# A change to a kernel

A Trainium2 kernel in Tile for eight cores. Each change is traced through the code before it is run; then its result is given, and at the end why.

## The inputs

From the reference program:

~~~python
D_MODEL = 1024
BATCH = 1
SEQ = 256
DEPTH = 1
CHUNK = 64
SG_BLOCK = 128
A_WIDTH = 1024
A_GROUPS = 8
A_GROUP_DIM = A_WIDTH // A_GROUPS
B_WIDTH = 1024
B_GROUPS = 8
CONV_WIDTH = 3
D_FF = 4 * D_MODEL
N_BRANCHES = 2
EPS = 1e-6
IN_COLS = 2 * A_WIDTH + 3 * B_WIDTH + N_BRANCHES * D_MODEL
DEPTH_2 = 2
Q_BLOCK = 128
ROPE_THETA = 500000.0
NORM_EPS = 1e-6
N_MIXERS = 2
DA_HEADS = 8
DA_HEAD_DIM = D_MODEL // (2 * DA_HEADS)
DA_ROT = DA_HEAD_DIM // 4
MLA_HEADS = 16
MLA_Q_RANK = 384
MLA_KV_RANK = 256
MLA_NOPE = 64
MLA_ROPE = 32
MLA_V = 64
FFN_HIDDEN = 2816
N_DA_LAYERS = (DEPTH_2 + N_MIXERS - 1) // N_MIXERS
N_MLA_LAYERS = DEPTH_2 // N_MIXERS
_drawn_inputs = setup_float32
def setup_float32(seed=0):
    out = dict(first_inputs(seed))
    for name, value in second_inputs(seed + 1).items():
        if name != "x":
            out[name + "_2"] = value
    return out
def setup_float32(seed=0):
    import zlib
    import numpy as np
    out = dict(_drawn_inputs(seed))
    spreads = {}
    factors = {'b_gate': 8.0,
     'attn_norm_g_2': 5.714,
     'ffn_norm_g_2': 7.228,
     'da_lam_q1_2': 8.0,
     'da_lam_k1_2': 3.233,
     'da_lam_q2_2': 2.768,
     'da_subln_g_2': 7.923,
     'mla_q_norm_g_2': 25.026,
     'mla_kv_norm_g_2': 30.852,
     'ffn_conv_b_2': 6.789,
     'final_norm_g_2': 32.211}
    for name, (base, spread) in spreads.items():
        noise = np.random.default_rng([zlib.crc32(name.encode()), seed]).standard_normal(out[name].shape)
        drawn = base * np.exp(spread * noise) if base else spread * noise
        out[name] = __import__('jax').numpy.asarray(drawn.astype(out[name].dtype))
    for name, factor in factors.items():
        out[name] = (out[name] * factor).astype(out[name].dtype)
    return out
def setup_inputs():
    return {k: jnp.asarray(v).astype(jnp.bfloat16) for k, v in setup_float32(0).items()}
~~~

## The kernel

This version passes the check below. Parts that the changes do not touch are left out, as marked.

~~~python
import numpy as np
from concourse import mybir
import concourse.bass as bass
AF = mybir.ActivationFunctionType
ALU = mybir.AluOpType
AX = mybir.AxisListType
BF = mybir.dt.bfloat16
F32 = mybir.dt.float32
HF = mybir.dt.float16
CORES = ("core_a", "core_b", "hbm")
EPS = 1e-6
JO = (0, 128, 224)
T = 128
H = (0, 1)
def input_shard_spec():
    col = (None, None, CORES)
    return {
        "norm_v_g": (None, CORES),
        "w_s": (None, CORES, None, None),
        "b_s": (None, CORES, None),
        "conv_w": col,
        "w_proj_a": col,
# ... lines 23 to 37 left out
def _rope(theta, rot):
    inv = theta ** (-np.arange(0, rot, 2, dtype=np.float32) / np.float32(rot))
    ang = np.arange(256, dtype=np.float32)[:, None] * inv[None, :]
    return np.cos(ang).astype(np.float32), np.sin(ang).astype(np.float32)
def kernel(tc, ins, outs):
# ... lines 43 to 45 left out
    V, A, PE, G = nc.vector, nc.scalar, nc.tensor, nc.gpsimd
# ... lines 47 to 49 left out
    def halves(c, s):
        c2 = np.concatenate([c, c], 1)
        s2 = np.concatenate([-s, s], 1)
        t = np.concatenate([c2, s2], 1)
        return t.reshape(2, 128, -1).transpose(1, 0, 2)
# ... lines 55 to 62 left out
    NCONST = consts.shape[1]
# ... lines 64 to 66 left out
    NSEM = 66
    ET = mybir.EngineType
    ORDERED = {ET.PE, ET.DVE, ET.Activation, ET.Pool, ET.SP}
    with (
        tc.sbuf_pool(name="wts", bufs=1) as wp,
        tc.sbuf_pool(name="act", bufs=1) as ap,
        tc.sbuf_pool(name="tmp", bufs=2) as tp,
        tc.psum_pool(name="ps", bufs=1) as pp,
    ):
        pid = nc.sync.partition_id()
        def mm_ps(shape, dt=F32, tag="mm", bufs=6):
            return pp.tile(shape, dt, name=tag, tag=tag, bufs=bufs)
        def tr_ps(shape):
            return pp.tile(shape, BF, name="tr", tag="tr", bufs=2)
        sync = mybir.DependencyInfo(mybir.DependencyClass.Sync, mybir.DependencyReason.DATA)
        paced = []
        def dma(dst, src, after=None, window=None):
            d = nc.sync.dma_start(out=dst, in_=src)
            if after is not None:
                tc.add_manual_dep(d.ins, after.ins.name, sync, reason="load behind the exchanges")
            if window:
                if len(paced) >= window:
                    tc.add_manual_dep(d.ins, paced[-window].ins.name, sync, reason="few loads in flight")
                paced.append(d)
            return d
        xh = []
        for h in H:
            t = tp.tile([128, 1024], BF, name=f"x{h}", tag="k2", bufs=4)
            dma(t[:], ins["x"][0, h * T:(h + 1) * T, :])
            xh.append(t)
        ck = ap.tile([128, NCONST], F32, name="ck")
        gB = tp.tile([128, 1024], BF, name="gB", tag="k2", bufs=4)
        dma(gB[:], ins["norm_mix_g"][0].partition_broadcast(128))
        dma(ck[:, 0:128], consts_d[:, 0:128])
        win = wp.tile([128, 7, 8, 128], BF, name="win", tag="regA")
        win_src = ins["w_in"][0].rearrange("(k p) (g c) -> p k g c", p=128, g=7)
        def load_win(g):
            dma(win[:, g], win_src[:, :, g, bass.ds(pid * 128, 128)], window=3)
# ... lines 105 to 107 left out
        smA = ap.tile([32, 128], BF, name="smA")
        V.memset(smA[:], 0.0)
        def rows(lo, n, src):
            dma(smA[lo:lo + n, :], src)
# ... lines 112 to 123 left out
        ws_sb = wp.tile([128, 128], BF, name="ws_sb")
        dma(ws_sb[:], ins["w_s"][0, 0])
        bs_b = ap.tile([128, 128], BF, name="bs_b")
        dma(bs_b[:], ins["b_s"][0, 0].partition_broadcast(128))
        load_win(0)
        xs_tok = ap.tile([128, 2, 128], BF, name="xs_tok")
# ... lines 130 to 132 left out
        def load_sq(name, **kw):
            t = wp.tile([128, 8, 128], BF, name=name)
            dma(t[:], ins[name][0].rearrange("(p k) c -> p k c", k=8), **kw)
            return t
# ... lines 137 to 139 left out
        def load_ff1(after):
            w = wp.tile([128, 8, 512], BF, name="wff1", tag="regB")
            s = ins["w_ff1"][0].rearrange("(k p) c -> p k c", p=128)
            for i in range(4):
                dma(w[:, 2 * i:2 * i + 2], s[:, 2 * i:2 * i + 2], after=after, window=2)
            return w
        def load_ff2(after):
            w = wp.tile([128, 4, 1024], BF, name="wff2", tag="regC")
            s = ins["w_ff2"][0].rearrange("(k p) c -> p k c", p=128)
            for i in range(4):
                dma(w[:, i], s[:, i], after=after, window=2)
            return w
        def load_qkv(after):
            w = wp.tile([128, 8, 384], BF, name="wqkv")
            s = ins["da_w_qkv_2"][0].rearrange("(k p) (g c) -> p k g c", p=128, g=3)
            for g in range(3):
                for k in range(0, 8, 4):
                    dma(w[:, k:k + 4, g * 128:(g + 1) * 128], s[:, k:k + 4, g, bass.ds(pid * 128, 128)], after=after, window=2)
            return w
        lamt = ap.tile([1, 4, 64], BF, name="lamt")
        smB = ap.tile([32, 384], BF, name="smB")
        V.memset(smB[:], 0.0)
        cbr = ap.tile([1, 4, 384], BF, name="cbr")
        G.memset(cbr[:], 0.0)
        def load_small(after):
            for i, n in enumerate(["da_lam_q1_2", "da_lam_k1_2", "da_lam_q2_2", "da_lam_k2_2"]):
                dma(lamt[:, i, :], ins[n], after=after)
            dma(ck[:, 128:NCONST], consts_d[:, 128:NCONST], after=after)
            cw_src = ins["ffn_conv_w_2"].rearrange("l t (g c) -> (l t g) c", g=2)
            cb_src = ins["ffn_conv_b_2"].rearrange("l (g c) -> (l g) c", g=2)
            for d0, s0, n in ((0, 0, 256), (288, 256, 96)):
                dma(smB[0:12, d0:d0 + n], cw_src[:, bass.ds(pid * 352 + s0, n)], after=after)
                dma(cbr[:, :, d0:d0 + n], cb_src[:, bass.ds(pid * 352 + s0, n)].unsqueeze(0), after=after)
            dma(oneh[:], oneh_d[bass.ds(pid, 1), :, :].rearrange("a p j -> p (a j)"), after=after)
        oneh = ap.tile([128, 8], F32, name="oneh")
        wup, wdn = [], []
        def load_up(l, after):
            u = wp.tile([128, 8, 2, 352], BF, name=f"wup{l}", tag="regB" if l else "regA")
            s = ins["ffn_w_up_2"][l].rearrange("(k p) (g c) -> p k g c", p=128, g=2)
            for g in range(2):
                for k in range(0, 8, 2):
                    dma(u[:, k:k + 2, g, :], s[:, k:k + 2, g, bass.ds(pid * 352, 352)], after=after, window=2)
            wup.append(u)
        def load_dn(l, after):
            d = wp.tile([128, 3, 1024], BF, name=f"wdn{l}", tag="regC" if l else "regD")
            for k, o in enumerate(JO):
                dma(d[:, k, :], ins["ffn_w_down_2"][l, o:o + 128, :], after=after, window=2)
            wdn.append(d)
        def load_mla(after):
            wmi = wp.tile([128, 8, 128], BF, name="wmi")
            s = ins["mla_w_in_2"][0].rearrange("(k p) c -> p k c", p=128)
            off = nc.s_assert_within(pid * 128 - (pid >= 5) * (pid * 128 - 544), 0, 544)
            dma(wmi[:], s[:, :, bass.ds(off, 128)], after=after, window=2)
            wuq = wp.tile([128, 3, 192], BF, name="wuq")
            dma(wuq[:], ins["mla_w_uq_2"][0].rearrange("(k p) c -> p k c", p=128), after=after, window=2)
            wukv = wp.tile([128, 2, 256], BF, name="wukv")
            dma(wukv[:], ins["mla_w_ukv_2"][0].rearrange("(k p) c -> p k c", p=128), after=after, window=2)
            return wmi, wuq, wukv
        id_f = ck[:, 0:128]
        id_b = ap.tile([128, 128], BF, name="id_b")
        V.tensor_copy(out=id_b[:], in_=id_f)
        rope_d = ck[:, 128:192].rearrange("p (h j) -> p h j", h=2)
        rope_m = ck[:, 192:320].rearrange("p (h j) -> p h j", h=2)
        ones_f = ap.tile([128, 128], F32, name="ones_f")
        V.memset(ones_f[:], 1.0)
        ocol = ap.tile([128, 1], F32, name="ocol")
        V.memset(ocol[:], 1.0 / 1024)
        ocol1 = ap.tile([128, 1], F32, name="ocol1")
        V.memset(ocol1[:], 1.0)
        orow = ap.tile([1, 128], BF, name="orow")
        V.memset(orow[:], 1.0)
        mhalf = ap.tile([128, 2], F32, name="mhalf")
        V.memset(mhalf[:], -0.5)
        def rsq(dst, src, eps=None):
            n = dst.shape[-1]
            if eps is not None:
                V.tensor_scalar(out=src, in0=src, scalar1=eps, scalar2=None, op0=ALU.add)
            G.tensor_tensor(out=dst, in0=src, in1=mhalf[:, 0:n], op=ALU.pow)
        maskq = ap.tile([1, 128], BF, name="maskq")
        V.memset(maskq[:], 0.0)
        V.memset(maskq[:, 0:64], 1.0)
        maskk = ap.tile([1, 256], BF, name="maskk")
# ... lines 222 to 225 left out
        sc = ap.tile([128, 32], F32, name="sc")
        V.tensor_copy(out=sc[:], in_=ps[:])
        col = lambda i: sc[:, i:i + 1]
        hb = ap.tile([128, 2], F32, name="hb")
        V.tensor_scalar(out=hb[:], in0=sc[:, 12:14], scalar1=0.5, scalar2=None, op0=ALU.mult)
        gffh = ap.tile([128, 1], F32, name="gffh")
        V.tensor_scalar(out=gffh[:], in0=col(14), scalar1=0.5, scalar2=None, op0=ALU.mult)
        gsub = ap.tile([128, 1], F32, name="gsub")
        V.tensor_scalar(out=gsub[:], in0=col(20), scalar1=0.8, scalar2=None, op0=ALU.mult)
        g2 = ap.tile([128, 1], F32, name="g2")
        V.tensor_mul(g2[:], col(15), col(26))
        epsc = ap.tile([128, 2], F32, name="epsc")
        V.memset(epsc[:], 0.0)
        V.memset(epsc[:, 0:1], EPS / 8)
        wsT = ap.tile([128, 128], BF, name="wsT")
        ps = tr_ps([128, 128])
        PE.transpose(ps[:], ws_sb[:], id_b[:])
        V.tensor_copy(out=wsT[:], in_=ps[:])
# ... lines 244 to 246 left out
        def new_x(i):
            xfp[i] = ap.tile([128, 256], F32, name=f"xf{i}", tag="xf", bufs=2)
            xgp[i] = ap.tile([128, 256], F32, name=f"xgp{i}", tag="xgp", bufs=2)
        new_x(0)
        GI = {1: 14, 2: 15, 3: 17, 4: 16, 5: 18, 6: 19}
# ... lines 252 to 254 left out
        V.tensor_copy(out=xfp[0][:], in_=ps[:])
# ... lines 256 to 258 left out
        def rbuf(name, shape, dt=BF):
            t = ap.tile(shape, dt, name=name)
            shared.append(t)
            return t
# ... lines 263 to 270 left out
        with tc.collective(replica_groups=groups, shared_outs=[t[:] for t in shared], sems=NSEM) as cc, tc.manual_schedule(engines=ORDERED):
            free = list(cc.sems)
            def send(dst, src, **kw):
                sem = free.pop()
                inc = cc.remote_dma_broadcast_einops(dst[:], src, remote_sem=sem, **kw)
                cc.wait_inc(sem, inc, acquire=[dst[:]])
            def ag(dst, src):
                send(dst, src, repeat="R p f -> S p R f")
            def ag_mix(dst, src):
                send(dst, src, repeat="R (q k) f -> S (R q) k f", sizes={"k": 8})
            def ag_col(dst, src):
                send(dst, src, repeat="R p f -> S p (R f)")
            def a2a(dst, src):
                send(dst, src, rearrange="R p S f -> S p R f")
            hs = lambda h: slice(h * T, (h + 1) * T)
            def ftile(name, shape=(128, T), dt=F32, **kw):
                return tp.tile(list(shape), dt, name=name, **kw)
            def proj8(w, acts, n=T, m=128, tok=False):
                p = mm_ps([m, n])
                last = len(acts) - 1
                for i, x in enumerate(acts):
                    for k in range(8):
                        l, r = (x[:, k, :], w(k)) if tok else (w(k), x[:, k, :])
                        PE.matmul(p[:], l, r, start=i == 0 and k == 0, stop=i == last and k == 7)
                return p
            def bcast(r):
                dg = ftile("dg")
                V.tensor_scalar(out=dg[:], in0=id_f, scalar1=r, scalar2=None, op0=ALU.mult)
                p = mm_ps([128, T])
                PE.matmul(p[:], ones_f[:], dg[:], start=True, stop=True)
                return p
            def x2norm1(h):
                ms = tp.tile([128, 2], F32, name="ms2")
                V.reduce_sum(ms[:], smallc["x2"][h][:].rearrange("p (r f) -> p f r", f=2), axis=AX.X)
                V.scalar_tensor_tensor(out=ms[:, 1:2], in0=ms[:, 0:1], scalar=EPS, in1=ms[:, 1:2], op0=ALU.mult, op1=ALU.add)
                r = tp.tile([128, 2], F32, name="r2")
                rsq(r[:], ms[:])
                return r
            def x2norm2(h, r):
                p = bcast(r[:, 0:1])
                xn = xfp[2][:, hs(h)]
                V.tensor_mul(xn, p[:], xn)
                G.tensor_scalar(out=xgp[2][:, hs(h)], in0=xn, scalar1=col(GI[3]), scalar2=None, op0=ALU.mult)
            def rcol(cols_t):
                ms = tp.tile([128, 1], F32, name="ms")
                V.reduce_sum(ms[:], cols_t[:], axis=AX.X)
                r = tp.tile([128, 1], F32, name="r")
                rsq(r[:], ms[:])
                return r, ms
            def rbcast(cols_t):
                r, _ = rcol(cols_t)
                p = bcast(r[:])
                rb = ftile("rb")
                A.copy(out=rb[:], in_=p[:])
                return rb
            def reduce8(srcs):
                p = mm_ps([128, T])
                idn = id_b
                last = len(srcs) - 1
                for i, src in enumerate(srcs):
                    for r in range(8):
                        PE.matmul(p[:], idn[:], src[:, r, :], start=i == 0 and r == 0, stop=i == last and r == 7)
                return p
            def partials(name, h, w, nk, zs, dt):
                two = len(zs) == 2
                part = tp.tile([128, 8, T], dt, name="part", tag="k2", bufs=4)
                if two:
                    plo = tp.tile([128, 8, T], dt, name="plo", tag="k2", bufs=4)
                for q in range(2):
                    p = mm_ps([128, 4, T])
                    for s4 in range(4):
                        s_ = q * 4 + s4
                        for i, z in enumerate(zs):
                            for k in range(nk):
                                PE.matmul(p[:, s4, :], w[:, k, s_ * 128:(s_ + 1) * 128], z[:, k, :], start=i == 0 and k == 0, stop=i == len(zs) - 1 and k == nk - 1)
                    qs = slice(q * 4, q * 4 + 4)
                    if q == 0 or two:
                        ev = A.copy(out=part[:, qs, :], in_=p[:])
                    else:
                        ev = V.tensor_copy(out=part[:, qs, :], in_=p[:])
                    if two:
                        V.tensor_sub(plo[:, qs, :], p[:], part[:, qs, :])
                a2a(big[name][h], part[:])
                if two:
                    a2a(low[name][h], plo[:])
                return ev
            late = {}
            def late_setup():
                lp = tp.tile([1, 2, 64], F32, name="lp")
                V.tensor_mul(lp[:, 0, :], lamt[:, 0, :], lamt[:, 1, :])
                V.tensor_mul(lp[:, 1, :], lamt[:, 2, :], lamt[:, 3, :])
                ls = ap.tile([1, 2], F32, name="ls")
                V.reduce_sum(ls[:], lp[:], axis=AX.X)
                le = ap.tile([1, 2], F32, name="le")
                A.activation(out=le[:], in_=ls[:], func=AF.Exp)
                lm = ap.tile([1, 1], F32, name="lm")
                V.scalar_tensor_tensor(out=lm[:], in0=le[:, 1:2], scalar=-0.2, in1=le[:, 0:1], op0=ALU.add, op1=ALU.subtract)
                ps = mm_ps([128, 1])
                PE.matmul(ps[:], ones_f[0:1, :], lm[:], start=True, stop=True)
                nlam = ap.tile([128, 1], F32, name="nlam")
                V.tensor_copy(out=nlam[:], in_=ps[:])
                ps = tr_ps([128, 3, 32])
                for j in range(3):
                    PE.transpose(ps[:, j, :], smB[:, j * 128:(j + 1) * 128], id_b[0:32, 0:32])
                cvc = ap.tile([128, 3, 32], F32, name="cvc")
                V.tensor_copy(out=cvc[:], in_=ps[:])
                V.tensor_scalar(out=cvc[:, :, 1:32:2], in0=cvc[:, :, 1:32:2], scalar1=0.5, scalar2=None, op0=ALU.mult)
                for l in range(2):
                    V.tensor_scalar(out=cbr[:, 2 * l + 1, :], in0=cbr[:, 2 * l + 1, :], scalar1=0.5, scalar2=None, op0=ALU.mult)
                gsel = tp.tile([128, 8], F32, name="gsel")
                V.tensor_copy(out=gsel[:], in_=oneh[:])
                V.tensor_mul(gsel[:, 0:5], oneh[:, 0:5], sc[:, 21:26])
                gm = ap.tile([128, 1], F32, name="gm")
                V.reduce_sum(gm[:], gsel[:], axis=AX.X)
                cvp = ap.tile([128, 36], BF, name="cvp")
                V.tensor_copy(
                    out=cvp[:].rearrange("p (l g j t) -> p l g j t", l=2, g=2, j=3),
                    in_=cvc[:, :, 0:12].rearrange("p j (l t g) -> p l g j t", l=2, t=3),
                )
                late.update(nlam=nlam, cvp=cvp, gm=gm)
            def fdiag(l, lo, hi):
                if lo == 0:
                    late[l] = ap.tile([128, 18, 128], BF, name=f"fd{l}", tag="fd", bufs=1)
                V.tensor_mul(
                    late[l][:, lo:hi, :],
                    id_b[:].unsqueeze(1).to_broadcast([128, hi - lo, 128]),
                    late["cvp"][:, l * 18 + lo:l * 18 + hi].unsqueeze(2).to_broadcast([128, hi - lo, 128]),
                )
            hT = wp.tile([128, 2, 2, 8, T], BF, name="hT", tag="regD")
            junk = tp.tile([128, 1024], BF, name="junk", tag="k2", bufs=4)
            early = ap.tile([128, 8, T], F32, name="early", tag="fd", bufs=1)
            zc = ap.tile([128, 258], F32, name="zc")
            V.memset(zc[:, 0:2], 0.0)
            both = lambda n, h: [big[n][h], low[n][h]]
            W = {}
            kT = ap.tile([128, 256], F32, name="kT", tag="kT")
            vv = ap.tile([128, 2, 128], F32, name="vv")
            r0s = []
            for h in H:
                ss = tp.tile([128, 1], F32, name="ss")
                A.activation(out=junk[:], in_=xh[h][:], func=AF.Square, scale=1.0 / 32, accum_out=ss[:])
                r0 = tp.tile([128, 1], F32, name="r0")
                rsq(r0[:], ss[:], EPS)
                r0s.append(r0)
            def stats(i, h, sqs):
                if i == 2:
                    pr = mm_ps([128, 2])
                    PE.matmul(pr[:, 0:1], sqs[0][:], ocol[:], start=True, stop=True)
                    PE.matmul(pr[:, 1:2], sqs[1][:], ocol[:], start=True, stop=True)
                    cw = tp.tile([128, 2], F32, name="cw2")
                    V.tensor_add(cw[:], pr[:], epsc[:])
                else:
                    pr = mm_ps([128, 1])
                    PE.matmul(pr[:], sqs[0][:], ocol[:], start=True, stop=True)
                    cw = tp.tile([128, 1], F32, name="cw")
                    V.tensor_scalar(out=cw[:], in0=pr[:], scalar1=EPS / 8, scalar2=None, op0=ALU.add)
                ag_col(smallc[f"x{i}"][h], cw[:])
                if i < 6 and i != 2:
                    G.tensor_scalar(out=xgp[i][:, hs(h)], in0=xfp[i][:, hs(h)], scalar1=g2[:] if i == 1 else col(GI[i + 1]), scalar2=None, op0=ALU.mult)
            def xstage(i, h, p, g_ap, coef):
                if i not in xfp:
                    new_x(i)
                if i == 2:
                    pz = ftile("pz")
                    V.tensor_mul(pz[:], p[:], rb2[h][:])
                    p = pz
                xg = ftile("xg", dt=BF)
                ev = V.scalar_tensor_tensor(out=xg[:], in0=p[:], scalar=g_ap, in1=xgp[i - 1][:, hs(h)], op0=ALU.mult, op1=ALU.add)
                ag(big[f"x{i}"][h], xg[:])
                xn = xfp[i][:, hs(h)]
                V.scalar_tensor_tensor(out=xn, in0=p[:], scalar=coef, in1=xfp[i - 1][:, hs(h)], op0=ALU.mult, op1=ALU.add)
                sq = ftile("sq")
                A.activation(out=sq[:], in_=xn, func=AF.Square)
                if i < 5:
                    xt = ftile("xt")
                    V.scalar_tensor_tensor(out=xt[:], in0=p[:], scalar=g_ap, in1=xg[:], op0=ALU.mult, op1=ALU.subtract)
                    xl = ftile("xl", dt=BF)
                    ev = V.tensor_add(xl[:], xt[:], xgp[i - 1][:, hs(h)])
                    ag(low[f"x{i}"][h], xl[:])
                if i != 2:
                    return [sq], ev
                V.tensor_scalar(out=xn, in0=xn, scalar1=col(26), scalar2=None, op0=ALU.mult)
                sq2 = ftile("sq2")
                A.activation(out=sq2[:], in_=xn, func=AF.Square)
                return [sq, sq2], ev
            rb2 = {}
            kTm = None
            vm = None
            def stream(h):
                for q in range(2):
                    hx = tp.tile([128, 512], F32, name="hx", tag="hx", bufs=2)
                    V.scalar_tensor_tensor(out=hx[:], in0=xh[h][:, q * 512:(q + 1) * 512], scalar=r0s[h][:], in1=gB[:, q * 512:(q + 1) * 512], op0=ALU.mult, op1=ALU.mult)
                    p = mm_ps([128, 4, T])
                    for k in range(4):
                        PE.transpose(p[:, k, :], hx[:, k * 128:(k + 1) * 128], id_f)
                    A.copy(out=hT[:, h, 0, q * 4:q * 4 + 4, :], in_=p[:])
                    V.tensor_sub(hT[:, h, 1, q * 4:q * 4 + 4, :], p[:], hT[:, h, 0, q * 4:q * 4 + 4, :])
                hts = [hT[:, h, 0], hT[:, h, 1]]
                inp = lambda g: proj8(lambda k: win[:, g, k, :], hts)
                vg, u, ta, tb = early[:, h], early[:, 2 + h], early[:, 4 + h], early[:, 6 + h]
                yield
                p = proj8(lambda k: win[:, 1, k, :], hts, tok=True)
                A.activation(out=vg, in_=p[:], func=AF.Gelu)
                sv = tp.tile([128, 1], F32, name="sv")
                jk = ftile("junk2", dt=BF)
                A.activation(out=jk[:], in_=vg, func=AF.Square, scale=1.0 / 32, accum_out=sv[:])
                ag_col(smallc["v"][h], sv[:])
                yield
# ... lines 479 to 483 left out
                cv = ftile("cv")
                V.tensor_scalar(out=cv[:], in0=zc[:, h * T:h * T + T], scalar1=col(9), scalar2=None, op0=ALU.mult)
                for k in (1, 2):
                    V.scalar_tensor_tensor(out=cv[:], in0=zc[:, h * T + k:h * T + k + T], scalar=col(9 + k), in1=cv[:], op0=ALU.mult, op1=ALU.add)
                yield
                p = inp(2)
# ... lines 490 to 498 left out
                ms = tp.tile([128, 1], F32, name="ms")
                V.reduce_sum(ms[:], smallc["v"][h][:], axis=AX.X)
                rv = tp.tile([128, 1], F32, name="rv")
# ... lines 502 to 534 left out
                if h == 1:
                    W["ff2"] = load_ff2(ev)
                    load_small(ev)
                yield
                p = proj8(lambda k: wout[:, k, :], both("m", h))
                sqs, _ = xstage(1, h, p, gffh[:], 0.5)
                yield
                stats(1, h, sqs)
                wff1 = W["ff1"]
                s = ftile("zs", (128, 4, T), tag="k2", bufs=4)
                zh = ftile("zh", (128, 4, T), BF, tag="k1", bufs=6)
                zl = ftile("zl", (128, 4, T), BF, tag="k1", bufs=6)
                for jj in (0, 2):
                    py = mm_ps([128, 2, T])
                    for j in range(2):
                        for i, x in enumerate(both("x1", h)):
                            for k in range(8):
                                PE.matmul(py[:, j, :], wff1[:, k, (jj + j) * 128:(jj + j + 1) * 128], x[:, k, :], start=i == 0 and k == 0, stop=i == 1 and k == 7)
                    js = slice(jj, jj + 2)
                    A.activation(out=s[:, js], in_=py[:], func=AF.Relu)
                    ev = A.activation(out=zh[:, js], in_=s[:, js], func=AF.Square)
                    V.tensor_mul(s[:, js], s[:, js], s[:, js])
                    V.tensor_sub(zl[:, js], s[:, js], zh[:, js])
                if h == 0:
                    W["qkv"] = load_qkv(ev)
                    W["do"] = load_sq("da_w_o_2", after=ev, window=2)
                yield
                ev = partials("r1", h, W["ff2"], 4, [zh, zl], BF)
                ms = tp.tile([128, 1], F32, name="ms")
                V.reduce_sum(ms[:], smallc["x1"][h][:], axis=AX.X)
                rr = tp.tile([128, 1], F32, name="rr")
                V.reciprocal(out=rr[:], in_=ms[:])
                p = bcast(rr[:])
                rb2[h] = ftile("rb2")
                A.copy(out=rb2[h][:], in_=p[:])
                if h == 0:
                    load_up(0, ev)
                else:
                    load_dn(0, ev)
                    W["mla"] = load_mla(ev)
                    W["mo"] = load_sq("mla_w_o_2", after=ev, window=2)
                    late_setup()
                yield
                sqs, _ = xstage(2, h, reduce8(both("r1", h)), g2[:], 1.0)
                yield
                stats(2, h, sqs)
                if h == 1:
                    fdiag(0, 0, 9)
                p = proj8(lambda k: W["qkv"][:, k, :], both("x2", h), n=384, tok=True)
                r2 = x2norm1(h)
                r = r2[:, 1:2]
                qk = ftile("qk", (128, 4, 64), tag="k1", bufs=6)
                V.tensor_scalar(out=qk[:].rearrange("p a d -> p (a d)"), in0=p[:, 0:256], scalar1=r, scalar2=None, op0=ALU.mult)
                A.activation(out=vv[:, h, :], in_=p[:, 256:384], func=AF.Copy, scale=r)
                cs = rope_d[:, h, 0:16].unsqueeze(1).to_broadcast([128, 4, 16])
                sn = rope_d[:, h, 16:24].unsqueeze(1).to_broadcast([128, 4, 8])
                sp = rope_d[:, h, 24:32].unsqueeze(1).to_broadcast([128, 4, 8])
                P = tp.tile([128, 4, 16], F32, name="ropeP")
                Q = tp.tile([128, 4, 16], F32, name="ropeQ")
                V.tensor_mul(P[:], qk[:, :, 0:16], cs)
                V.tensor_mul(Q[:, :, 0:8], qk[:, :, 8:16], sn)
                V.tensor_mul(Q[:, :, 8:16], qk[:, :, 0:8], sp)
                V.tensor_add(qk[:, :, 0:16], P[:], Q[:])
                yield
                pt = mm_ps([128, 2, T])
                for i in range(2):
                    PE.transpose(pt[:, i, :], qk[:, 2 * i:2 * i + 2, :].rearrange("p a d -> p (a d)"), id_f)
                qt = ftile("qt")
                V.tensor_copy(out=qt[:], in_=pt[:, 0, :])
                A.copy(out=kT[:, hs(h)], in_=pt[:, 1, :])
                yield
                n = T * (h + 1)
                pcs, lcs = [], []
                for c in range(2):
                    p = mm_ps([128, n])
                    PE.matmul(p[:], maskq[:], maskk[:, 256 - n:256], start=True, stop=False)
                    PE.matmul(p[:], qt[c * 64:(c + 1) * 64, :], kT[c * 64:(c + 1) * 64, 0:n], start=False, stop=True)
                    nm = tp.tile([128, 1], F32, name=f"nm{c}")
                    V.tensor_reduce(out=nm[:], in_=p[:], axis=AX.X, op=ALU.max, negate=True)
                    nms = tp.tile([128, 1], F32, name=f"nms{c}")
                    V.tensor_scalar(out=nms[:], in0=nm[:], scalar1=0.125, scalar2=None, op0=ALU.mult)
                    e = ftile(f"e{c}", (128, 256), tag="k1", bufs=6)
                    l = tp.tile([128, 1], F32, name=f"l{c}")
                    A.activation(out=e[:, 0:n], in_=p[:], func=AF.Exp, scale=0.125, bias=nms[:], accum_out=l[:])
                    pcs.append(e)
                    lcs.append(l)
                x2norm2(h, r2)
                rls = []
                for c in range(2):
                    rl = tp.tile([128, 1], F32, name=f"rl{c}")
                    V.reciprocal(out=rl[:], in_=lcs[c][:])
                    rls.append(rl)
                c1 = tp.tile([128, 1], F32, name="c1")
                V.tensor_mul(c1[:], rls[1][:], late["nlam"][:])
                V.tensor_scalar(out=pcs[1][:, 0:n], in0=pcs[1][:, 0:n], scalar1=c1[:], scalar2=None, op0=ALU.mult)
                V.scalar_tensor_tensor(out=pcs[0][:, 0:n], in0=pcs[0][:, 0:n], scalar=rls[0][:], in1=pcs[1][:, 0:n], op0=ALU.mult, op1=ALU.add)
                yield
                pt = mm_ps([128, h + 1, T])
                for i in range(h + 1):
                    PE.transpose(pt[:, i, :], pcs[0][:, i * T:(i + 1) * T], id_f)
                aT = ftile("aT", (128, 2, T), tag="k1", bufs=6)
                A.copy(out=aT[:, 0:h + 1, :], in_=pt[:])
                yield
                po = mm_ps([128, T])
                for i in range(h + 1):
                    PE.matmul(po[:], aT[:, i, :], vv[:, i, :], start=i == 0, stop=i == h)
                sq = ftile("sqo")
                so = tp.tile([128, 1], F32, name="so")
                A.activation(out=sq[:], in_=po[:], func=AF.Square, scale=128.0 ** -0.5, accum_out=so[:])
                ri = tp.tile([128, 1], F32, name="ri")
                rsq(ri[:], so[:], EPS)
                on = ftile("on")
                V.tensor_scalar(out=on[:], in0=po[:], scalar1=ri[:], scalar2=None, op0=ALU.mult)
                yield
                pt = mm_ps([128, T])
                PE.transpose(pt[:], on[:], id_f)
                hi, lo = ftile("sh", dt=BF), ftile("sl", dt=BF)
                V.tensor_scalar(out=hi[:], in0=pt[:], scalar1=gsub[:], scalar2=None, op0=ALU.mult)
                ag_mix(big["o2"][h], hi[:])
                V.scalar_tensor_tensor(out=lo[:], in0=pt[:], scalar=gsub[:], in1=hi[:], op0=ALU.mult, op1=ALU.subtract)
                ag_mix(low["o2"][h], lo[:])
                if h == 1:
                    fdiag(0, 9, 18)
                yield
                p = proj8(lambda k: W["do"][:, k, :], both("o2", h))
                sqs, _ = xstage(3, h, p, col(GI[3]), 1.0)
                yield
                stats(3, h, sqs)
                yield from conv_ffn(h, 0, "x3", "r2", HF, 1)
                sqs, _ = xstage(4, h, reduce8([big["r2"][h]]), col(GI[4]), 1.0)
                yield
                stats(4, h, sqs)
                wmi, wuq, wukv = W["mla"]
                p = proj8(lambda k: wmi[:, k, :], both("x4", h))
                hi, lo = ftile("sh", dt=BF), ftile("sl", dt=BF)
                V.tensor_scalar(out=hi[:], in0=p[:], scalar1=late["gm"][:], scalar2=None, op0=ALU.mult)
                ag(big["C"][h], hi[:])
                V.scalar_tensor_tensor(out=lo[:], in0=p[:], scalar=late["gm"][:], in1=hi[:], op0=ALU.mult, op1=ALU.subtract)
                ag(low["C"][h], lo[:])
                sq = ftile("sq")
                A.activation(out=sq[:], in_=p[:], func=AF.Square)
                yield
                pr = mm_ps([128, 1])
                PE.matmul(pr[:], sq[:], ocol1[:], start=True, stop=True)
                cw = tp.tile([128, 1], F32, name="cw")
                V.tensor_copy(out=cw[:], in_=pr[:])
                ag_col(smallc["C"][h], cw[:])
                r4, ms = rcol(smallc["x4"][h])
                ep = tp.tile([128, 1], F32, name="ep")
                V.tensor_scalar(out=ep[:], in0=ms[:], scalar1=EPS, scalar2=None, op0=ALU.mult)
                if h == 1:
                    fdiag(1, 0, 9)
                yield
                cas = both("C", h)
                pq = mm_ps([128, 192])
                for i, ca in enumerate(cas):
                    for k in range(3):
                        PE.matmul(pq[:], ca[:, k, :], wuq[:, k, :], start=i == 0 and k == 0, stop=i == 1 and k == 2)
                pkv = mm_ps([128, 288])
                for i, ca in enumerate(cas):
                    for k in range(2):
                        PE.matmul(pkv[:, 0:256], ca[:, 3 + k, :], wukv[:, k, :], start=i == 0 and k == 0, stop=i == 1 and k == 1)
                for i, ca in enumerate(cas):
                    PE.matmul(pkv[:, 256:288], ca[:, 5, :], id_b[:, 96:128], start=i == 0, stop=i == 1)
                sC = smallc["C"][h]
                sqc = tp.tile([128, 2], F32, name="sqc")
                V.reduce_sum(sqc[:, 0:1], sC[:, 0:3], axis=AX.X)
                V.reduce_sum(sqc[:, 1:2], sC[:, 3:5], axis=AX.X)
                mq = tp.tile([128, 2], F32, name="mq")
                V.tensor_scalar(out=mq[:, 0:1], in0=sqc[:, 0:1], scalar1=1.0 / 384, scalar2=ep[:], op0=ALU.mult, op1=ALU.add)
                V.tensor_scalar(out=mq[:, 1:2], in0=sqc[:, 1:2], scalar1=1.0 / 256, scalar2=ep[:], op0=ALU.mult, op1=ALU.add)
                rq = tp.tile([128, 2], F32, name="rq")
                rsq(rq[:], mq[:])
                qb = tp.tile([128, 2, 96], F32, name="qb")
                kb = tp.tile([128, 2, 96], F32, name="kb")
                pe3 = tp.tile([128, 3, 32], F32, name="pe3")
# ... lines 711 to 720 left out
                P = tp.tile([128, 3, 32], F32, name="ropeP2")
                Q = tp.tile([128, 3, 32], F32, name="ropeQ2")
# ... lines 723 to 732 left out
                qt = tp.tile([96, 2, T], F32, name="qtm", tag="k1", bufs=6)
                V.tensor_copy(out=qt[:], in_=pt[:, 0:2, :])
                A.copy(out=kTm[:, :, hs(h)], in_=pt[:, 2:4, :])
                yield
                SCL = 96.0 ** -0.5
                n = T * (h + 1)
                p = mm_ps([128, 2, n])
                for a in range(2):
                    PE.matmul(p[:, a, :], maskq[:], maskk[:, 256 - n:256], start=True, stop=False)
                    PE.matmul(p[:, a, :], qt[:, a, :], kTm[:, a, 0:n], start=False, stop=True)
                nm = tp.tile([128, 2], F32, name="nmm")
                V.tensor_reduce(out=nm[:], in_=p[:], axis=AX.X, op=ALU.max, negate=True)
                nms = tp.tile([128, 2], F32, name="nmsm")
                V.tensor_scalar(out=nms[:], in0=nm[:], scalar1=SCL, scalar2=None, op0=ALU.mult)
                l = tp.tile([128, 2], F32, name="lmm")
                e = tp.tile([128, 2, 256], BF, name="em", tag="k1", bufs=6)
                for a in range(2):
                    A.activation(out=e[:, a, 0:n], in_=p[:, a, :], func=AF.Exp, scale=SCL, bias=nms[:, a:a + 1], accum_out=l[:, a:a + 1])
                rl = tp.tile([128, 2], F32, name="rlm")
                V.reciprocal(out=rl[:], in_=l[:])
                for a in range(2):
                    V.tensor_scalar(out=e[:, a, 0:n], in0=e[:, a, 0:n], scalar1=rl[:, a:a + 1], scalar2=None, op0=ALU.mult)
                if h == 1:
                    fdiag(1, 9, 18)
                yield
                pt = tr_ps([128, 2, h + 1, T])
                for a in range(2):
                    for i in range(h + 1):
                        PE.transpose(pt[:, a, i, :], e[:, a, i * T:(i + 1) * T], id_b[:])
                aT = tp.tile([128, 2, 2, T], BF, name="aTm", tag="k1", bufs=6)
                V.tensor_copy(out=aT[:, 0, 0:h + 1, :], in_=pt[:, 0])
                A.copy(out=aT[:, 1, 0:h + 1, :], in_=pt[:, 1])
                yield
                po = mm_ps([128, T])
                for a in range(2):
                    for i in range(h + 1):
# ... lines 769 to 773 left out
                p = proj8(lambda k: W["mo"][:, k, :], [big["o3"][h]])
                sqs, _ = xstage(5, h, p, col(GI[5]), 1.0)
                yield
                stats(5, h, sqs)
                yield from conv_ffn(h, 1, "x5", "r3", BF, 0)
                sqs, _ = xstage(6, h, reduce8([big["r3"][h]]), col(GI[6]), 1.0)
# ... lines 780 to 786 left out
                ot = tp.tile([128, 8, T], BF, name="ot", tag="k2", bufs=4)
# ... lines 788 to 791 left out
            def conv_ffn(h, l, src, rname, dt, nlo):
                if h == 0:
                    uus[l] = ap.tile([128, 6, 258], dt, name=f"uu{l}", tag="uu", bufs=1)
# ... lines 795 to 817 left out
                th = tp.tile([128, 3, T], F32, name="th", tag="k15", bufs=2)
                A.activation(out=th[:], in_=pcv[0][:], func=AF.Tanh, scale=0.5)
                V.scalar_tensor_tensor(out=th[:], in0=th[:], scalar=1.0, in1=pcv[0][:], op0=ALU.add, op1=ALU.mult)
                ac = tp.tile([128, 3, T], dt, name="ac", tag="k75", bufs=2)
# ... lines 822 to 829 left out
            kTm = ap.tile([96, 2, 256], F32, name="kTm", tag="kTm")
            vm = ap.tile([128, 2, 2, 64], BF, name="vm")
# ... lines 832 to 839 left out
~~~

## The check

Each version is built for the chip and then run in the instruction-level simulator with its race detector on. The run must end, and the outputs must be finite and agree with the reference within bounds. A version can fail by a data race, a semaphore race, a deadlock, NaN or inf, wrong values, a read of memory that it has not written, or a refusal by the build. The simulator fills memory that was never written with NaN and refuses most reads of bytes that still belong to an earlier tile. Tile gives a tile its slot at its first write; tiles of one tag take their slots in the order in which the code first writes them, while other ready work may be reordered; a deadlock over slots is found when the kernel is built. The race detector takes semaphore waits and drains, with what follows from them, as order. Queue order serves between TensorE's matmuls and transposes, except in the row-tile case below; on another engine it does not order a compute instruction's write after an earlier compute instruction's read, whatever the distance. It also counts as data races, when nothing orders them, two engines on one PSUM bank and 32-partition quadrant, reads included; two matmuls from different row tiles of one tiling mode into one bank and quadrant; and two Pool instructions in which different Q7 cores both read or both write the same 16 partitions, the cores being counted from each operand's start partition. A wait on an engine's compute instruction covers its earlier compute instructions. Most reads of SBUF or PSUM bytes last written under another tensor's name are refused, padding included.

## Change 1, to the kernel above

~~~diff
--- before.py
+++ after.py
@@ -77,7 +77,7 @@
         def mm_ps(shape, dt=F32, tag="mm", bufs=6):
             return pp.tile(shape, dt, name=tag, tag=tag, bufs=bufs)
         def tr_ps(shape):
-            return pp.tile(shape, BF, name="tr", tag="tr", bufs=2)
+            return pp.tile(shape, BF, name="tr", tag="tr", bufs=1)
         sync = mybir.DependencyInfo(mybir.DependencyClass.Sync, mybir.DependencyReason.DATA)
         paced = []
         def dma(dst, src, after=None, window=None):
@@ -293,9 +293,11 @@
                         l, r = (x[:, k, :], w(k)) if tok else (w(k), x[:, k, :])
                         PE.matmul(p[:], l, r, start=i == 0 and k == 0, stop=i == last and k == 7)
                 return p
-            def bcast(r):
+            def diag(r):
                 dg = ftile("dg")
                 V.tensor_scalar(out=dg[:], in0=id_f, scalar1=r, scalar2=None, op0=ALU.mult)
+                return dg
+            def bcast(dg):
                 p = mm_ps([128, T])
                 PE.matmul(p[:], ones_f[:], dg[:], start=True, stop=True)
                 return p
@@ -307,7 +309,7 @@
                 rsq(r[:], ms[:])
                 return r
             def x2norm2(h, r):
-                p = bcast(r[:, 0:1])
+                p = bcast(diag(r[:, 0:1]))
                 xn = xfp[2][:, hs(h)]
                 V.tensor_mul(xn, p[:], xn)
                 G.tensor_scalar(out=xgp[2][:, hs(h)], in0=xn, scalar1=col(GI[3]), scalar2=None, op0=ALU.mult)
@@ -319,7 +321,7 @@
                 return r, ms
             def rbcast(cols_t):
                 r, _ = rcol(cols_t)
-                p = bcast(r[:])
+                p = bcast(diag(r[:]))
                 rb = ftile("rb")
                 A.copy(out=rb[:], in_=p[:])
                 return rb
@@ -390,7 +392,7 @@
                 late.update(nlam=nlam, cvp=cvp, gm=gm)
             def fdiag(l, lo, hi):
                 if lo == 0:
-                    late[l] = ap.tile([128, 18, 128], BF, name=f"fd{l}", tag="fd", bufs=1)
+                    late[l] = ap.tile([128, 18, 128], BF, name=f"fd{l}", tag="fd" if l else "fd0", bufs=1)
                 V.tensor_mul(
                     late[l][:, lo:hi, :],
                     id_b[:].unsqueeze(1).to_broadcast([128, hi - lo, 128]),
@@ -398,6 +400,10 @@
                 )
             hT = wp.tile([128, 2, 2, 8, T], BF, name="hT", tag="regD")
             junk = tp.tile([128, 1024], BF, name="junk", tag="k2", bufs=4)
+            wps = pp.tile([128, 512], F32, name="wps", tag="wps", bufs=1)
+            def warm(n):
+                for _ in range(n):
+                    PE.matmul(wps[:].rearrange("p (a t) -> p a t", a=4), id_b[:], id_b[:].unsqueeze(1).to_broadcast([128, 4, 128]), start=True, stop=True)
             early = ap.tile([128, 8, T], F32, name="early", tag="fd", bufs=1)
             zc = ap.tile([128, 258], F32, name="zc")
             V.memset(zc[:, 0:2], 0.0)
@@ -441,28 +447,34 @@
                 V.scalar_tensor_tensor(out=xn, in0=p[:], scalar=coef, in1=xfp[i - 1][:, hs(h)], op0=ALU.mult, op1=ALU.add)
                 sq = ftile("sq")
                 A.activation(out=sq[:], in_=xn, func=AF.Square)
+                sqs = [sq]
+                if i == 2:
+                    V.tensor_scalar(out=xn, in0=xn, scalar1=col(26), scalar2=None, op0=ALU.mult)
+                    sq2 = ftile("sq2")
+                    A.activation(out=sq2[:], in_=xn, func=AF.Square)
+                    sqs.append(sq2)
                 if i < 5:
                     xt = ftile("xt")
                     V.scalar_tensor_tensor(out=xt[:], in0=p[:], scalar=g_ap, in1=xg[:], op0=ALU.mult, op1=ALU.subtract)
                     xl = ftile("xl", dt=BF)
                     ev = V.tensor_add(xl[:], xt[:], xgp[i - 1][:, hs(h)])
                     ag(low[f"x{i}"][h], xl[:])
-                if i != 2:
-                    return [sq], ev
-                V.tensor_scalar(out=xn, in0=xn, scalar1=col(26), scalar2=None, op0=ALU.mult)
-                sq2 = ftile("sq2")
-                A.activation(out=sq2[:], in_=xn, func=AF.Square)
-                return [sq, sq2], ev
+                return sqs, ev
             rb2 = {}
             kTm = None
             vm = None
             def stream(h):
+                hxs = []
                 for q in range(2):
-                    hx = tp.tile([128, 512], F32, name="hx", tag="hx", bufs=2)
+                    hx = tp.tile([128, 512], F32, name="hx", tag="hx", bufs=3)
                     V.scalar_tensor_tensor(out=hx[:], in0=xh[h][:, q * 512:(q + 1) * 512], scalar=r0s[h][:], in1=gB[:, q * 512:(q + 1) * 512], op0=ALU.mult, op1=ALU.mult)
+                    hxs.append(hx)
+                if h == 0:
+                    warm(6)
+                for q in range(2):
                     p = mm_ps([128, 4, T])
                     for k in range(4):
-                        PE.transpose(p[:, k, :], hx[:, k * 128:(k + 1) * 128], id_f)
+                        PE.transpose(p[:, k, :], hxs[q][:, k * 128:(k + 1) * 128], id_f)
                     A.copy(out=hT[:, h, 0, q * 4:q * 4 + 4, :], in_=p[:])
                     V.tensor_sub(hT[:, h, 1, q * 4:q * 4 + 4, :], p[:], hT[:, h, 0, q * 4:q * 4 + 4, :])
                 hts = [hT[:, h, 0], hT[:, h, 1]]
@@ -555,16 +567,21 @@
                     ev = A.activation(out=zh[:, js], in_=s[:, js], func=AF.Square)
                     V.tensor_mul(s[:, js], s[:, js], s[:, js])
                     V.tensor_sub(zl[:, js], s[:, js], zh[:, js])
+                if h == 1:
+                    late_setup()
+                    for i in range(0, 18, 3):
+                        fdiag(0, i, i + 3)
                 if h == 0:
                     W["qkv"] = load_qkv(ev)
                     W["do"] = load_sq("da_w_o_2", after=ev, window=2)
                 yield
-                ev = partials("r1", h, W["ff2"], 4, [zh, zl], BF)
                 ms = tp.tile([128, 1], F32, name="ms")
                 V.reduce_sum(ms[:], smallc["x1"][h][:], axis=AX.X)
                 rr = tp.tile([128, 1], F32, name="rr")
                 V.reciprocal(out=rr[:], in_=ms[:])
-                p = bcast(rr[:])
+                dg = diag(rr[:])
+                ev = partials("r1", h, W["ff2"], 4, [zh, zl], BF)
+                p = bcast(dg)
                 rb2[h] = ftile("rb2")
                 A.copy(out=rb2[h][:], in_=p[:])
                 if h == 0:
@@ -573,27 +590,25 @@
                     load_dn(0, ev)
                     W["mla"] = load_mla(ev)
                     W["mo"] = load_sq("mla_w_o_2", after=ev, window=2)
-                    late_setup()
                 yield
                 sqs, _ = xstage(2, h, reduce8(both("r1", h)), g2[:], 1.0)
                 yield
                 stats(2, h, sqs)
-                if h == 1:
-                    fdiag(0, 0, 9)
                 p = proj8(lambda k: W["qkv"][:, k, :], both("x2", h), n=384, tok=True)
                 r2 = x2norm1(h)
                 r = r2[:, 1:2]
                 qk = ftile("qk", (128, 4, 64), tag="k1", bufs=6)
-                V.tensor_scalar(out=qk[:].rearrange("p a d -> p (a d)"), in0=p[:, 0:256], scalar1=r, scalar2=None, op0=ALU.mult)
+                p4 = p[:, 0:256].rearrange("p (a d) -> p a d", a=4)
+                A.activation(out=qk[:, :, 16:64], in_=p4[:, :, 16:64], func=AF.Copy, scale=r)
                 A.activation(out=vv[:, h, :], in_=p[:, 256:384], func=AF.Copy, scale=r)
                 cs = rope_d[:, h, 0:16].unsqueeze(1).to_broadcast([128, 4, 16])
                 sn = rope_d[:, h, 16:24].unsqueeze(1).to_broadcast([128, 4, 8])
                 sp = rope_d[:, h, 24:32].unsqueeze(1).to_broadcast([128, 4, 8])
                 P = tp.tile([128, 4, 16], F32, name="ropeP")
                 Q = tp.tile([128, 4, 16], F32, name="ropeQ")
-                V.tensor_mul(P[:], qk[:, :, 0:16], cs)
-                V.tensor_mul(Q[:, :, 0:8], qk[:, :, 8:16], sn)
-                V.tensor_mul(Q[:, :, 8:16], qk[:, :, 0:8], sp)
+                V.scalar_tensor_tensor(out=P[:], in0=p4[:, :, 0:16], scalar=r, in1=cs, op0=ALU.mult, op1=ALU.mult)
+                V.scalar_tensor_tensor(out=Q[:, :, 0:8], in0=p4[:, :, 8:16], scalar=r, in1=sn, op0=ALU.mult, op1=ALU.mult)
+                V.scalar_tensor_tensor(out=Q[:, :, 8:16], in0=p4[:, :, 0:8], scalar=r, in1=sp, op0=ALU.mult, op1=ALU.mult)
                 V.tensor_add(qk[:, :, 0:16], P[:], Q[:])
                 yield
                 pt = mm_ps([128, 2, T])
@@ -604,34 +619,27 @@
                 A.copy(out=kT[:, hs(h)], in_=pt[:, 1, :])
                 yield
                 n = T * (h + 1)
-                pcs, lcs = [], []
+                p = mm_ps([128, 2, n])
                 for c in range(2):
-                    p = mm_ps([128, n])
-                    PE.matmul(p[:], maskq[:], maskk[:, 256 - n:256], start=True, stop=False)
-                    PE.matmul(p[:], qt[c * 64:(c + 1) * 64, :], kT[c * 64:(c + 1) * 64, 0:n], start=False, stop=True)
-                    nm = tp.tile([128, 1], F32, name=f"nm{c}")
-                    V.tensor_reduce(out=nm[:], in_=p[:], axis=AX.X, op=ALU.max, negate=True)
-                    nms = tp.tile([128, 1], F32, name=f"nms{c}")
-                    V.tensor_scalar(out=nms[:], in0=nm[:], scalar1=0.125, scalar2=None, op0=ALU.mult)
-                    e = ftile(f"e{c}", (128, 256), tag="k1", bufs=6)
-                    l = tp.tile([128, 1], F32, name=f"l{c}")
-                    A.activation(out=e[:, 0:n], in_=p[:], func=AF.Exp, scale=0.125, bias=nms[:], accum_out=l[:])
-                    pcs.append(e)
-                    lcs.append(l)
-                x2norm2(h, r2)
-                rls = []
-                for c in range(2):
-                    rl = tp.tile([128, 1], F32, name=f"rl{c}")
-                    V.reciprocal(out=rl[:], in_=lcs[c][:])
-                    rls.append(rl)
-                c1 = tp.tile([128, 1], F32, name="c1")
-                V.tensor_mul(c1[:], rls[1][:], late["nlam"][:])
-                V.tensor_scalar(out=pcs[1][:, 0:n], in0=pcs[1][:, 0:n], scalar1=c1[:], scalar2=None, op0=ALU.mult)
-                V.scalar_tensor_tensor(out=pcs[0][:, 0:n], in0=pcs[0][:, 0:n], scalar=rls[0][:], in1=pcs[1][:, 0:n], op0=ALU.mult, op1=ALU.add)
+                    PE.matmul(p[:, c, :], maskq[:], maskk[:, 256 - n:256], start=True, stop=False)
+                    PE.matmul(p[:, c, :], qt[c * 64:(c + 1) * 64, :], kT[c * 64:(c + 1) * 64, 0:n], start=False, stop=True)
+                nm = tp.tile([128, 2], F32, name="nmm")
+                V.tensor_reduce(out=nm[:], in_=p[:], axis=AX.X, op=ALU.max, negate=True)
+                nms = tp.tile([128, 2], F32, name="nmsm")
+                V.tensor_scalar(out=nms[:], in0=nm[:], scalar1=0.125, scalar2=None, op0=ALU.mult)
+                e = ftile("e", (128, 2, 256), tag="k2f", bufs=2)
+                l = tp.tile([128, 2], F32, name="lmm")
+                for c in (1, 0):
+                    A.activation(out=e[:, c, 0:n], in_=p[:, c, :], func=AF.Exp, scale=0.125, bias=nms[:, c:c + 1], accum_out=l[:, c:c + 1])
+                rl = tp.tile([128, 2], F32, name="rlm")
+                V.reciprocal(out=rl[:, 1:2], in_=l[:, 1:2])
+                V.tensor_scalar(out=e[:, 1, 0:n], in0=e[:, 1, 0:n], scalar1=rl[:, 1:2], scalar2=late["nlam"][:], op0=ALU.mult, op1=ALU.mult)
+                V.reciprocal(out=rl[:, 0:1], in_=l[:, 0:1])
+                V.scalar_tensor_tensor(out=e[:, 0, 0:n], in0=e[:, 0, 0:n], scalar=rl[:, 0:1], in1=e[:, 1, 0:n], op0=ALU.mult, op1=ALU.add)
                 yield
                 pt = mm_ps([128, h + 1, T])
                 for i in range(h + 1):
-                    PE.transpose(pt[:, i, :], pcs[0][:, i * T:(i + 1) * T], id_f)
+                    PE.transpose(pt[:, i, :], e[:, 0, i * T:(i + 1) * T], id_f)
                 aT = ftile("aT", (128, 2, T), tag="k1", bufs=6)
                 A.copy(out=aT[:, 0:h + 1, :], in_=pt[:])
                 yield
@@ -653,8 +661,7 @@
                 ag_mix(big["o2"][h], hi[:])
                 V.scalar_tensor_tensor(out=lo[:], in0=pt[:], scalar=gsub[:], in1=hi[:], op0=ALU.mult, op1=ALU.subtract)
                 ag_mix(low["o2"][h], lo[:])
-                if h == 1:
-                    fdiag(0, 9, 18)
+                x2norm2(h, r2)
                 yield
                 p = proj8(lambda k: W["do"][:, k, :], both("o2", h))
                 sqs, _ = xstage(3, h, p, col(GI[3]), 1.0)
@@ -683,7 +690,8 @@
                 ep = tp.tile([128, 1], F32, name="ep")
                 V.tensor_scalar(out=ep[:], in0=ms[:], scalar1=EPS, scalar2=None, op0=ALU.mult)
                 if h == 1:
-                    fdiag(1, 0, 9)
+                    for i in range(0, 18, 3):
+                        fdiag(1, i, i + 3)
                 yield
                 cas = both("C", h)
                 pq = mm_ps([128, 192])
@@ -752,8 +760,6 @@
                 V.reciprocal(out=rl[:], in_=l[:])
                 for a in range(2):
                     V.tensor_scalar(out=e[:, a, 0:n], in0=e[:, a, 0:n], scalar1=rl[:, a:a + 1], scalar2=None, op0=ALU.mult)
-                if h == 1:
-                    fdiag(1, 9, 18)
                 yield
                 pt = tr_ps([128, 2, h + 1, T])
                 for a in range(2):
~~~

### Trace

1. Hunks in order:
 - `tr_ps`: tag "tr" drops from 2 banks to 1.
 - `bcast` is split into `diag` (SBUF tag "dg") and `bcast(dg)`, with callers `x2norm2` and `rbcast` adapted.
 - `fdiag`: layer 0 gets its own tag "fd0", 18*128*2 = 4608 B.
 - New PSUM tile `wps` (tag "wps", bufs=1) and `warm(n)`.
 - `xstage`: the `i == 2` block moves ahead of the `xl` block.
 - `stream` head: "hx" goes to bufs=3, scaling comes before transposes, `warm(6)` for h=0.
 - `late_setup()` and all of `fdiag(0, ...)` move to the end of stream 1's FF1 segment.
 - `dg` is built before `partials("r1", ...)`.
 - Rope reads PSUM through `p4`; ScalarE writes `qk[:, :, 16:64]`.
 - Differential attention: both score maps go into one tile `p = mm_ps([128, 2, n])`, with `e` in new tag "k2f", and [128,2] statistics.
 - `x2norm2(h, r2)` moves after the o2 sends.
 - `fdiag(1, ...)` runs in six calls.

2. PSUM count. "mm" keeps 6 banks, "tr" has 1, "wps" has 1: 8 of 8 banks. `wps` is 512*4 = 2048 B, one bank. The largest visible "tr" tile is [128,2,2,128] bf16, 1024 B. Capacity closes.

3. Does one "tr" slot deadlock? `wsT`: the transpose is followed at once by `V.tensor_copy(out=wsT[:], in_=ps[:])`. `late_setup`: three transposes, then the copy to `cvc`. MLA: transposes, then the two `aT` copies, with no `yield` between. Each visible tile is read out before the next is written, so the second writer waits only on reads earlier in program order. Some early users are left out.

4. `warm(6)`: the stationary operand is `id_b`, the moving operand `id_b` broadcast to [128,4,128], 512 columns. `id_b` is written by `V.tensor_copy(out=id_b[:], in_=id_f)` before the collective block. Each matmul has start and stop, and nobody reads `wps`. All six use the full 128-row array, so queue order serves.

5. "hx" with 3 slots: stream 0 fills slots 0 and 1, stream 1 fills 2 and then 0. The refill of slot 0 waits on stream 0's four transposes of `hxs[0]`, issued earlier if stream 0 starts first. The driver is left out, but each segment holds both writes and transposes.

6. Does the moved `late_setup` read before its loads? `lamt`, `smB`, `cbr` and `oneh` are written by `load_small(ev)` under `if h == 1`, two yields earlier in the same stream. The padding of `smB` and `cbr` is memset. `fdiag(0, i, i + 3)` follows `late.update(...)`, so `cvp` exists; i = 0, 3, ..., 15 covers 0 to 18, and only i=0 creates the tile. "fd" now holds `early`, then `fd1`; `fd1`'s first write comes far after the printed uses of `early`. Every new read has an earlier writer.

7. `xstage` at i=2: ScalarE squares `xn`, VectorE scales it in place, ScalarE squares again; Tile tracks these. `xt` and `xl` use `pz`, `xg` and `xgp[1]`, not `xn`, so values hold.

8. `x2norm2` later: `xstage(3, h, ...)` reads `xgp[2]` and `xfp[2]` only after the following yield. `r2` has two slots and exactly two users. First writes on "xgp" stay in the order 2, then 3. Nothing overtakes.

9. Rope: `P` = (p4[0:16]*r)*cs, and both halves of `Q` likewise, equal to the old products. Each VectorE instruction has one PSUM input. ScalarE writes columns 16 to 63, and `V.tensor_add` writes 0 to 15, so `qk` is fully written. Tile serialises the two engines on the bank. `dg` before `partials` is one live tile of two.

10. Space grows by 4608 (fd0) + 2048 (hx) + 4096 (k2f), with small offsets. The total cannot be formed because the shared buffers are left out.

11. Scores, h=1: n=256, so `p` is 2*256*4 = 2048 B, exactly one bank. Issue order: mask c=0 (K=1, partition 0), `qt[0:64]` by `kT[0:64]` into `p[:, 0, :]`, mask c=1, `qt[64:128]` by `kT[64:128]` into `p[:, 1, :]`. For h=0 both halves also lie in one bank. Does `start=True` of the second mask spoil map 0? Map 0's group is already complete and only bits are cleared, so accumulation is sound.

12. Are the two K=64 matmuls ordered? The first starts at SBUF partition 0, the second at 64: row tiles 0 and 64 of one 64-row mode. Both write all four quadrants of the same bank. Before the change each `c` had its own `p = mm_ps([128, n])`, hence its own bank. The Trainium skill's PSUM page states that two TensorE writes from different row tiles of one mode into one bank and quadrant raise a collision, and that software must order them.

13. Does something between them order them? The c=1 mask matmul lies between, a K=1 operand at row 0 in another tiling mode; it carries no semaphore. The c=1 product depends on `qt` and `kT`, which the c=0 product already awaited, so no new wait falls between. The Trainium skill does not say that a change of mode drains the array. MLA's similar loop differs: both `qt[:, a, :]` start at partition 0 with K=96.

14. Remaining softmax: `l[:, 1:2]` is written before its reciprocal; `rl` and `nlam` are both fp32 scalars; `e[:, 0, 0:n]` is complete before the transposes. The removed `nm0`/`l0` tiles take no needed wait with them.

15. Weighing: deadlock, stale reads and values close on the printed lines, while space stays unsummed. The open fault is step 12's pair, present for both h on every schedule, ordered only by queue order across row tiles. The forecast is a data race in the merged score bank, with the intervening mask matmul as the main doubt.

Verdict before the run: it fails with a data race (chance of passing: 37 in 100).

### Result

The version failed with a data race.

~~~text
concourse.bass_interp.WorkerRaceCondition: Worker process crashed during simulation: 2 (exit code 1), 3 (exit code 1), 4 (exit code 1), 5 (exit code 1), 6 (exit code 1), 7 (exit code 1), 8 (exit code 1)
Worker 2 raised bass_rust.PsumBankConflict: PSUM bank conflict (core 1): PE WRITE(mm_1409) and the earlier PE WRITE(mm_1409) both use PSUM bank 3, partitions 0-31, and nothing orders them: the earlier instruction is PE instruction #1346 and engine PE is only synchronized with PE instructions through #1341. PSUM collision: two Tensor Engine matmuls from different row tiles (stationary operands at SBUF partitions 0 and 64, tiling mode 64x128) write the same PSUM bank quadrant (partitions 0-127 and 0-127) without ordering. The PE array runs different row tiles of one tiling mode concurrently; on  [cut]
Prior Instruction I-1411 :  PE Matmult wait:S[Activation_88]>=46 out=[dt.float32@mm_1409_set:[[256, 128], [1, 128]]] in=[dt.float32@kT_254_set:[[256, 64], [1, 128]], dt.float32@qt_1400_set:[[128, 64], [1, 128]]] start_tensor_calc=False stop_tensor_calc=True tile_size=(64, 128) tile_position=(0, 0)  layer=timed_kernel
Current Instruction I-1413 :  PE Matmult out=[dt.float32@mm_1409_set+128:[[256, 128], [1, 128]]] in=[dt.float32@kT_254_set+16384:[[256, 64], [1, 128]], dt.float32@qt_1400_set+8192:[[128, 64], [1, 128]]] start_tensor_calc=False stop_tensor_calc=True tile_size=(64, 128) tile_position=(64, 0)  update:S[PE_88]+=4 layer=timed_kernel
Prior Instruction Traceback:
File "kernel.py", line 842, in kernel
next(g)
File "kernel.py", line 625, in stream
PE.matmul(p[:, c, :], qt[c * 64:(c + 1) * 64, :], kT[c * 64:(c + 1) * 64, 0:n], start=False, stop=True)
~~~

## Trying a fix

Step 12 found this fault. I-1411 and I-1413 are its pair at h=0: `mm_1409`, bank 3, row tiles 0 and 64, with `+128` as map 1. PE is synchronized only through #1341, short of #1346. The message is cut after "on". Each map needs its own bank.

~~~diff
--- before.py
+++ after.py
@@ -620,10 +620,12 @@
                 yield
                 n = T * (h + 1)
-                p = mm_ps([128, 2, n])
+                nm = tp.tile([128, 2], F32, name="nmm")
+                maps = []
                 for c in range(2):
-                    PE.matmul(p[:, c, :], maskq[:], maskk[:, 256 - n:256], start=True, stop=False)
-                    PE.matmul(p[:, c, :], qt[c * 64:(c + 1) * 64, :], kT[c * 64:(c + 1) * 64, 0:n], start=False, stop=True)
-                nm = tp.tile([128, 2], F32, name="nmm")
-                V.tensor_reduce(out=nm[:], in_=p[:], axis=AX.X, op=ALU.max, negate=True)
+                    p = mm_ps([128, n])
+                    PE.matmul(p[:], maskq[:], maskk[:, 256 - n:256], start=True, stop=False)
+                    PE.matmul(p[:], qt[c * 64:(c + 1) * 64, :], kT[c * 64:(c + 1) * 64, 0:n], start=False, stop=True)
+                    V.tensor_reduce(out=nm[:, c:c + 1], in_=p[:], axis=AX.X, op=ALU.max, negate=True)
+                    maps.append(p)
                 nms = tp.tile([128, 2], F32, name="nmsm")
                 V.tensor_scalar(out=nms[:], in0=nm[:], scalar1=0.125, scalar2=None, op0=ALU.mult)
@@ -631,5 +633,5 @@
                 l = tp.tile([128, 2], F32, name="lmm")
                 for c in (1, 0):
-                    A.activation(out=e[:, c, 0:n], in_=p[:, c, :], func=AF.Exp, scale=0.125, bias=nms[:, c:c + 1], accum_out=l[:, c:c + 1])
+                    A.activation(out=e[:, c, 0:n], in_=maps[c][:], func=AF.Exp, scale=0.125, bias=nms[:, c:c + 1], accum_out=l[:, c:c + 1])
                 rl = tp.tile([128, 2], F32, name="rlm")
                 V.reciprocal(out=rl[:, 1:2], in_=l[:, 1:2])
~~~

Two live PSUM tiles occupy two banks, so the row-tile 0 and row-tile 64 products no longer meet. The tag "mm" keeps six slots and PSUM stays at eight banks; both maps are read before the next yield, so the slot waits point backward. SBUF space is unchanged and the version already built. What remains is a fault behind the first one, in the moved `x2norm2` or the later layers; the printed lines show none. Chance of passing: 85 in 100.

The patched version passed the check.

The run confirms that two banks cure the fault in the simulator; the patched version was not run on a chip. The patch gives up the shared score bank and the single max reduction over both maps. The merged `e` and statistics tiles stay. "Each map needs its own bank" is too strong: a wait between the products would order them too. The printed lines show no other such pair. No hunk was tested alone.

## Why change 1 failed

The check, the message and the Trainium skill's PSUM page give the deciding rule: different row tiles of one tiling mode may not write one bank and quadrant on queue order alone. Before the change each `c` drew its own `mm_ps` tile.

A chip may be harmed: the page measured error 1004 from 4 fp32 columns for such pairs. Whether the mask matmul between them shields this pair there stays open.

The trace in hindsight. The forecast was right, and step 12 decided it.

Step 13's doubt about the intervening mask matmul is settled for the checker, which did not take it as order. The claim that this matmul "carries no semaphore" rested on a guess, as that instruction is not printed in the message. The point that no new wait orders the pair is borne out by the message: I-1413 prints no wait, and PE is synchronized only through #1341, before #1346.

One slip: step 9's "Each VectorE instruction has one PSUM input" is too wide. The three `scalar_tensor_tensor` have one each; `V.tensor_add(qk[:, :, 0:16], P[:], Q[:])` has none. Step 15's "for both h" follows from the code, but the message shows only h = 0. Steps 3, 5 and 10 left deadlock and space open on left-out lines; the patched version, which keeps those parts of the change, built and passed.

To carry over. When separate PSUM tiles are merged into one bank, compare the start partitions of the matmul operands that write it: two row tiles of one tiling mode on shared quadrants need more than queue order, and the check does not take another matmul issued between them as that order.
